# Strided softmax attention: every query attends to 16 keys per head

A Trainium2 kernel in Tile, and a series of changes to it. Each change is traced through the code, then its result is given.

The 96 heads are handled as 24 groups of four; each group's queries are loaded over SP, cast to bf16 on GpSimd (for the first three groups on GpSimd and ScalarE), and transposed by VectorE. TensorE multiplies them by `k_t`, VectorE subtracts the row maximum, ScalarE exponentiates, VectorE sums and inverts, GpSimd scales, and TensorE transposes the weights and multiplies them by `v_all`. `Program` records every step with its reads and writes, and `plan` turns these into per-lane semaphore waits inside one critical section. TensorE instead runs a loop of 13 turns with two groups each, held by the gate semaphores `turned`, `weighted` and `free`. Results are evicted into the freed query tiles, stored in runs of groups, and the last group is sent after the section.

## The reference

~~~python
import numpy as np
def setup_inputs():
    batch, heads, seq, dim = (8, 12, 1024, 64)
    return {'Q': np.random.randn(batch, heads, seq, dim).astype(np.float32), 'K': np.random.randn(batch, heads, seq, dim).astype(np.float32), 'V': np.random.randn(batch, heads, seq, dim).astype(np.float32), 'stride': 64}
def reference(Q: np.ndarray, K: np.ndarray, V: np.ndarray, stride: int) -> np.ndarray:
    batch, heads, seq, dim = Q.shape
    scale = 1.0 / np.sqrt(dim)
    result = np.zeros_like(V)
    for i in range(seq):
        attend_positions = np.arange(0, seq, stride)
        q = Q[:, :, i:i + 1, :].copy()
        k = K[:, :, attend_positions, :].copy()
        v = V[:, :, attend_positions, :].copy()
        scores = np.einsum('bhqd,bhkd->bhqk', q, k) * scale
        weights = np.exp(scores - np.max(scores, axis=-1, keepdims=True))
        weights = weights / (np.sum(weights, axis=-1, keepdims=True) + 1e-10)
        result[:, :, i, :] = np.einsum('bhqk,bhkd->bhqd', weights, v)[:, :, 0, :]
    return result.astype(np.float32)
import numpy as _np_drawn
_drawn = setup_inputs
def setup_inputs():
    _np_drawn.random.seed(228257001)
    return _drawn()
~~~

## The kernel

This version passes the check below.

~~~python
import dataclasses
import math
from contextlib import ExitStack
import concourse.bass as bass
import concourse.tile as tile
from concourse import bass_utils, mybir
from concourse._compat import with_exitstack
FP32 = mybir.dt.float32
BF16 = mybir.dt.bfloat16
I16 = mybir.dt.int16
I32 = mybir.dt.int32
AF = mybir.ActivationFunctionType
ALU = mybir.AluOpType
def _ap_with(ap: bass.AP, new_ap, extra_offset: int = 0) -> bass.AP:
    return dataclasses.replace(
        ap, ap=[list(p) for p in new_ap], offset=ap.offset + extra_offset
    )
def _copy(nc, out: bass.AP, in_: bass.AP):
    sides = [
        mybir.BassSymbolicTensorAccessPattern(
            ap=side.ap, dtype=side.dtype, bass_ap=side,
            is_dma=True, for_custom_bir_dma=True,
        )
        for side in (in_, out)
    ]
    return nc.sync.add_instruction(
        mybir.InstDMACopy(
            name=nc.get_next_instruction_name(), engine=mybir.EngineType.SP,
            ins=sides[:1], outs=sides[1:], queue="qSPDynamicHW",
            mode="Copy",
        )
    )
class Program:
    ENGINES = ("PE", "DVE", "ACT", "POOL", "SP")
    def __init__(self, nc, tc):
        self.nc, self.tc, self.ops = nc, tc, []
        self.writer, self.readers = {}, {}
    def op(self, engine, fn, reads=(), writes=(), after=(), lane=None, gate=None, gates=(), times=1, looped=False, last=False):
        i = len(self.ops)
        deps, own = set(after), set()
        for k in reads:
            deps.add(self.writer.get(k))
            own.add(self.writer.get(k))
        for k in writes:
            deps.update(self.readers.get(k, ()))
            deps.add(self.writer.get(k))
            own.add(self.writer.get(k))
        deps.discard(None)
        for k in reads:
            self.readers.setdefault(k, []).append(i)
        for k in writes:
            self.writer[k], self.readers[k] = i, []
        self.ops.append(dict(
            engine=engine, fn=fn, lane=lane or engine, deps=deps, own=own,
            gate=gate, gates=gates, times=times, last=last, looped=looped,
        ))
        return i
    def plan(self):
        known = {e: {} for e in self.ENGINES}
        before = {e: {} for e in self.ENGINES}
        signals = set()
        carriers = {}
        for i, o in enumerate(self.ops):
            if o["gate"]:
                carriers.setdefault(o["gate"], []).extend([i] * o["times"])
        def learn(e, d):
            for k, v in self.ops[d]["done"].items():
                known[e][k] = max(known[e].get(k, -1), v)
        for i, o in enumerate(self.ops):
            e, waits, gate_waits = o["engine"], [], list(o["gates"])
            for gate, n in o["gates"]:
                assert carriers[gate][n - 1] < i, (i, gate, n)
                learn(e, carriers[gate][n - 1])
            for d in sorted(o["deps"], reverse=True):
                p = self.ops[d]
                if p["lane"] == e and (e == "PE" or d not in o["own"]):
                    continue
                if known[e].get(p["lane"], -1) >= d:
                    continue
                assert not o["looped"], ("needs more gates", i, e, d, p["lane"])
                while d is not None and self.ops[d]["gate"]:
                    later = (j for j in range(d + 1, i) if self.ops[j]["lane"] == p["lane"])
                    d = next(later, None)
                if d is None:
                    raise AssertionError(("nothing behind the gate", i, e, p["gate"]))
                else:
                    waits.append(d)
                learn(e, d)
            o["waits"], o["gates"] = waits, gate_waits
            signals.update(waits)
            done = dict(known[e])
            if o["lane"] == e:
                for k, v in before[e].items():
                    done[k] = max(done.get(k, -1), v)
                before[e] = done
            done[o["lane"]] = i
            o["done"] = done
        counts = {}
        for i, o in enumerate(self.ops):
            transfer = o["lane"] != o["engine"]
            o["step"] = 16 if transfer else int(i in signals or o["engine"] == "PE" or o["last"])
            if o["gate"]:
                assert not transfer and i not in signals, (i, o)
                o["step"] = 0
            assert o["step"] or o["gate"] or not o["looped"], (i, o)
            if o["step"]:
                counts[o["lane"]] = counts.get(o["lane"], 0) + o["step"]
            o["count"] = counts.get(o["lane"], 0)
        return counts, list(carriers)
    def emit(self, loop):
        nc = self.nc
        engines = {
            "PE": nc.tensor, "DVE": nc.vector, "ACT": nc.scalar,
            "POOL": nc.gpsimd, "SP": nc.sync,
        }
        counts, names = self.plan()
        sems = {lane: nc.alloc_semaphore(f"at_{lane}") for lane in counts}
        gates = {name: nc.alloc_semaphore(f"gate_{name}") for name in names}
        with self.tc.tile_critical(no_gpsimd_drain=True):
            for e in ("ACT", "DVE", "POOL"):
                engines[e].addr_align(128, max_nops=0)
            begun = False
            for o in self.ops:
                if o["looped"]:
                    if not begun:
                        loop(sems, gates)
                        begun = True
                    continue
                for gate, n in o["gates"]:
                    assert o["engine"] == "PE" and not begun
                    engines[o["engine"]].wait_ge(gates[gate], n)
                for d in o["waits"]:
                    p = self.ops[d]
                    engines[o["engine"]].wait_ge(sems[p["lane"]], p["count"])
                r = o["fn"]()
                if o["gate"]:
                    r.then_inc(gates[o["gate"]], o["times"])
                elif o["step"]:
                    r.then_inc(sems[o["lane"]], o["step"])
            nc.sync.wait_ge(sems["ACT"], counts["ACT"])
        stores = [(sems[lane], n) for lane, n in counts.items() if lane.startswith("out")]
        return stores, [*sems.values(), *gates.values()]
@with_exitstack
def kernel_body(
    ctx: ExitStack,
    tc: tile.TileContext,
    Q: bass.AP,
    K: bass.AP,
    V: bass.AP,
    stride: int,
    out: bass.AP,
):
    nc = tc.nc
    B, H, S, D = Q.shape
    NK = S // stride
    scale = 1.0 / math.sqrt(D)
    P = 128
    HG = 4
    NG = B * H // HG
    NC = NG // 2
    SD = S * D
    TURN = 2
    assert B * H == NG * HG and S == 1024 and D == 64 and NK == 16 and NG % TURN == 0
    BUFS = 18
    RUN = 2
    assert NG % RUN == 0 and BUFS % RUN == 0
    sb = ctx.enter_context(tc.tile_pool(name="sb", bufs=1))
    ps = ctx.enter_context(tc.tile_pool(name="ps", bufs=1, space=bass.MemoryType.PSUM))
    edge = sb.tile([P, 32], FP32, name="edge")
    pairs = [sb.tile([P, RUN, 32 * D], FP32, name=f"pair{i}") for i in range(BUFS // RUN)]
    qn = [pairs[i // RUN][:, i % RUN] for i in range(BUFS)]
    k_raw = sb.tile([P, NC, D], FP32, name="k_raw")
    k_bf, k_r = [sb.tile([P, NC, D], BF16, name=f"k_half{i}") for i in range(2)]
    v_raw = sb.tile([P, NC, D], FP32, name="v_raw")
    qb = [sb.tile([P, 32 * D], BF16, name=f"qb{i}") for i in range(2)]
    qt = [sb.tile([P, 32 * D], BF16, name=f"qt{i}") for i in range(2)]
    identity = sb.tile([P, P], BF16, name="identity")
    sel = sb.tile([P, 2], FP32, name="sel")
    k_t = sb.tile([P, NG + 2, 2, 4 * NK], BF16, name="k_t")
    v_all = sb.tile([P, NG + 3, 4, D], BF16, name="v_all")
    top = [sb.tile([P, 32], FP32, name=f"top{i}") for i in range(2)]
    low = sb.tile([P, 32, NK], FP32, name="low")
    ex = [sb.tile([P, 32, NK], FP32, name=f"ex{i}") for i in range(2)]
    total = [sb.tile([P, 32], FP32, name=f"total{i}") for i in range(2)]
    rec = [sb.tile([P, 32], FP32, name=f"rec{i}") for i in range(2)]
    wt_all = sb.tile([P, 2, 32, NK], BF16, name="wt_all")
    wt = [wt_all[:, i] for i in range(2)]
    wb_all = sb.tile([P, 2, 8, P], BF16, name="wb_all")
    wb = [wb_all[:, i] for i in range(2)]
    sc_ps = [ps.tile([P, 512], FP32, name=f"sc{i}") for i in range(2)]
    tp_ps = [ps.tile([P, 8, D], BF16, name=f"tp{i}") for i in range(2)]
    o_ps = ps.tile([P, 4, 512], FP32, name="o")
    prog = Program(nc, tc)
    op = prog.op
    def load(g):
        n = 32
        op("SP", lambda: _copy(
            nc, qn[g % BUFS],
            _ap_with(Q, [[HG * SD // n, n], [1, HG * SD // n]], g * HG * SD),
        ), writes=[f"qn{g % BUFS}{h}" for h in range(2)], lane=f"q{g % BUFS}")
    kv_src = [[stride * D, P], [2 * HG * SD, NC], [1, D]]
    def load_rows(name, tile_, src, lane):
        op("SP", lambda: nc.sync.dma_start(tile_, _ap_with(src, kv_src)),
           writes=[name], lane=lane)
    load_rows("k_raw", k_raw, K, "k")
    load(0)
    load_rows("v_raw", v_raw, V, "v")
    for g in range(1, BUFS):
        load(g)
    op("POOL", lambda: nc.gpsimd.memset(identity, 0.0), writes=["identity"])
    op("POOL", lambda: nc.gpsimd.affine_select(
        out=identity, in_=identity, compare_op=ALU.not_equal, fill=1.0, base=0,
        pattern=[[-1, P]], channel_multiplier=1,
    ), reads=["identity"], writes=["identity"])
    op("DVE", lambda: nc.vector.memset(k_t, 0.0),
       writes=[f"k_t{c}{s}" for c in range(2) for s in range(4)])
    op("DVE", lambda: nc.vector.memset(wt_all, 0.0), writes=["wt0", "wt1"])
    op("DVE", lambda: nc.vector.memset(wb_all, 0.0),
       writes=[f"wb{i}{a}" for i in range(2) for a in range(2)])
    op("DVE", lambda: nc.vector.tensor_reduce(
        out=sel, in_=identity.rearrange("p (q h k) -> p h q k", h=2, k=NK),
        op=ALU.max, axis=mybir.AxisListType.XY,
    ), reads=["identity"], writes=["sel"])
    op("POOL", lambda: nc.gpsimd.memset(v_all.rearrange("p g s d -> p (g s d)").bitcast(FP32), 0.0),
       writes=[f"v{c}{a}{b}{m}" for c in range(2) for a in range(2) for b in range(2) for m in range(2)] + ["none"])
    def key_rows():
        op("ACT", lambda: nc.scalar.copy(k_bf, k_raw), reads=["k_raw"], writes=["k_bf"])
        op("DVE", lambda: nc.vector.transpose(
            k_r.rearrange("p n d -> p (n d)").bitcast(I32),
            k_bf.rearrange("p n d -> p (n d)").bitcast(I32),
        ), reads=["k_bf"], writes=["k_r"])
    def keys(c, h, engine):
        src, dst = 32 * (2 * c + h // 2), 32 * h
        col = NK * h
        fn = {"DVE": nc.vector.tensor_copy, "ACT": nc.scalar.copy}[engine]
        op(engine, lambda: fn(
            k_t[dst : dst + 32, c : NG : 2, :, col : col + NK],
            k_r[src : src + 32].rearrange(
                "p n (a k f) -> p a n f k", a=2, f=2
            )[:, h % 2],
        ), reads=["k_r"], writes=[f"k_t{c}{h}"])
    parts = (slice(0, 2), slice(2, NC))
    apart = []
    def values(c, a, b, m, engine="POOL"):
        src, dst, part = 32 * (2 * c + b), 32 * (2 * a + b), parts[m]
        fn = {"POOL": nc.gpsimd.tensor_copy, "ACT": nc.scalar.copy}[engine]
        op(engine, lambda: fn(
            v_all[dst : dst + 32, 3 + c + 2 * part.start : 3 + c + 2 * part.stop - 1 : 2, 2 * a + b],
            v_raw[src : src + 32, part],
        ), reads=["v_raw"] + apart * (engine == "POOL"), writes=[f"v{c}{a}{b}{m}"])
        if engine == "POOL":
            apart[:] = [f"v{c}{a}{b}{m}"]
    half = 16 * D
    def cast(g, shared):
        q, b = qn[g % BUFS], qb[g % 2]
        if shared:
            op("ACT", lambda: nc.scalar.copy(b[:, half:], q[:, half:]),
               reads=[f"qn{g % BUFS}1"], writes=[f"qb{g % 2}1"])
            op("POOL", lambda: nc.gpsimd.tensor_copy(out=b[:, 0:half], in_=q[:, 0:half]),
               reads=[f"qn{g % BUFS}0"] + apart, writes=[f"qb{g % 2}0"])
            apart[:] = [f"qb{g % 2}0"]
        else:
            op("POOL", lambda: nc.gpsimd.tensor_copy(out=b, in_=q),
               reads=[f"qn{g % BUFS}{h}" for h in range(2)] + apart,
               writes=[f"qb{g % 2}{h}" for h in range(2)])
            apart[:] = [f"qb{g % 2}0"]
    def transpose(g):
        k_in = {0: "0", 1: "1"}.get(g)
        words = qt[g % 2].bitcast(I32)
        if g >= NG:
            op("DVE", lambda: nc.vector.memset(edge[:, g - NG : g - NG + 1], 0.0), gate="turned")
            return
        op("DVE", lambda: nc.vector.transpose(
            _ap_with(words, [words.ap[0], [1, 2], [D, 16], [2, 32]]), qb[g % 2].bitcast(I32),
        ), reads=[f"qb{g % 2}0", f"qb{g % 2}1"] + [f"k_t{k_in}{h}" for h in range(4) if k_in],
           writes=[f"qt{g % 2}"], gate="turned")
    def score_products(g, k):
        for i in range(8):
            for f in range(2):
                r = nc.tensor.matmul(
                    sc_ps[g % 2][:, 64 * i : 64 * i + 64],
                    lhsT=_ap_with(qt[g % 2], [qt[g % 2].ap[0], [2, P]], extra_offset=2 * P * i + f),
                    rhs=k_t[:, k, f], start=f == 0, stop=f == 1,
                )
        return r
    def scores(g):
        op("PE", None, reads=[f"qt{g % 2}"] + [f"k_t{g % 2}{h}" for h in range(4)],
           writes=[f"sc{g % 2}"], gates=[("turned", g + 1)], looped=True)
    def largest(g):
        s = sc_ps[g % 2].rearrange("p (t k) -> p t k", k=NK)
        m = top[g % 2]
        op("DVE", lambda: nc.vector.tensor_reduce(
            out=m, in_=s, op=ALU.max, axis=mybir.AxisListType.X,
        ), reads=[f"sc{g % 2}"], writes=[f"top{g % 2}"])
        op("DVE", lambda: nc.vector.tensor_tensor(
            out=low, in0=s, in1=m.unsqueeze(2).to_broadcast([P, 32, NK]), op=ALU.subtract,
        ), reads=[f"sc{g % 2}", f"top{g % 2}"], writes=["low"])
    def raise_(g):
        op("ACT", lambda: nc.scalar.activation(
            out=ex[g % 2], in_=low, func=AF.Exp, bias=0.0, scale=scale,
        ), reads=["low"], writes=[f"ex{g % 2}"])
    def sums(g):
        op("DVE", lambda: nc.vector.tensor_reduce(
            out=total[g % 2], in_=ex[g % 2], op=ALU.add, axis=mybir.AxisListType.X,
        ), reads=[f"ex{g % 2}"], writes=[f"total{g % 2}"])
        op("DVE", lambda: nc.vector.reciprocal(rec[g % 2], total[g % 2]),
           reads=[f"total{g % 2}"], writes=[f"rec{g % 2}"])
    def weights(g):
        op("POOL", lambda: nc.gpsimd.tensor_tensor(
            out=wt[g % 2], in0=ex[g % 2],
            in1=rec[g % 2].unsqueeze(2).to_broadcast([P, 32, NK]), op=ALU.mult,
        ), reads=[f"ex{g % 2}", f"rec{g % 2}"] + [k for k in apart if k[0] == "v"], writes=[f"wt{g % 2}"], gate="weighted")
    def turn_products(g):
        for c in range(4):
            r = nc.tensor.transpose(
                tp_ps[g % 2][:, 2 * c : 2 * c + 2].rearrange("p a b -> p (a b)"),
                wt[g % 2][:, 8 * c : 8 * c + 8].rearrange("p t k -> p (t k)"), identity,
            )
        return r
    def turn(g):
        op("PE", None, reads=[f"wt{g % 2}", "identity"], writes=[f"tp{g % 2}"],
           gates=[("weighted", g + 1)] if g >= 0 else [], looped=True)
    def spread(g):
        for a in range(2):
            op("ACT", lambda a=a: nc.scalar.activation(
                out=wb[g % 2][:, :, 64 * a : 64 * a + 64], in_=tp_ps[g % 2],
                func=AF.Copy, scale=sel[:, a : a + 1],
            ), reads=[f"tp{g % 2}", "sel"], writes=[f"wb{g % 2}{a}"], gate="free" if a and not g else None)
    def output_products(g, k):
        for c in range(4):
            for u in range(2):
                r = nc.tensor.matmul(
                    _ap_with(
                        o_ps, [o_ps.ap[0], [128, 2], [256, 2], [1, D]],
                        extra_offset=512 * c + D * u,
                    ),
                    lhsT=wb[g % 2][:, 2 * c + u],
                    rhs=v_all[:, k].rearrange("p s d -> p (s d)"), start=True, stop=True,
                )
        return r
    def outputs(g):
        last = g == NG - 1
        op("PE", (lambda: output_products(g, g + 3)) if last else None, reads=[f"wb{g % 2}0", f"wb{g % 2}1"] + [
               f"v{g % 2}{a}{b}{int(g >= 4)}" if 0 <= g < NG else "none" for a in range(2) for b in range(2)
           ], writes=["o"], gates=[("free", g + 1)] if g >= 0 and not last else [], looped=not last)
    def evict(g):
        to = qn[g % BUFS].rearrange("p (b c x d) -> p c b (x d)", b=2, c=4, d=D)
        op("ACT", lambda: nc.scalar.copy(
            to, o_ps.rearrange("p c (b x) -> p c b x", b=2)
        ), reads=["o"], writes=[f"qn{g % BUFS}{n}" for n in range(2)], gate="free" if g < NG - 2 else None,
           last=g == NG - 1)
    def send(g, n):
        return _copy(
            nc,
            _ap_with(out, [[16 * D, P], [2 * SD, 2 * n], [1, 16 * D]], g * HG * SD),
            _ap_with(qn[g % BUFS], [pairs[0].ap[0], [1, 1], [1, 32 * n * D]]),
        )
    def store(g, n):
        op("SP", lambda: send(g, n), lane=f"out{g % BUFS // n}of{n}",
           reads=[f"qn{i % BUFS}{h}" for i in range(g, g + n) for h in range(2)])
    def idle(i):
        scores(i)
        turn(i - 2)
        outputs(i - 3)
    key_rows()
    for h in range(4):
        keys(0, h, "DVE")
    cast(0, True)
    transpose(0)
    for h in range(4):
        keys(1, h, "ACT")
    for c in range(2):
        for a in range(2):
            for b in range(2):
                values(c, a, b, 0)
    cast(1, True)
    idle(0)
    largest(0)
    raise_(0)
    transpose(1)
    idle(1)
    cast(2, True)
    sums(0)
    weights(0)
    early = dict(
        cast=(0, 1, 2), transpose=(0, 1), scores=(0, 1), largest=(0,), raise_=(0,), sums=(0,),
        weights=(0,),
    )
    small, large = [[(c, a, b, m) for c in range(2) for a in range(2) for b in range(2)] for m in range(2)]
    VALUES = {0: [(*q, "ACT") for q in large[:2]], 1: [(*q, "ACT") for q in large[2:4]]}
    VALUES.update((i + 2, [large[4 + i]]) for i in range(4))
    turns = (NG + 2) // TURN
    def queue(g):
        if g == NG - 2:
            store(g, 1)
        elif g % RUN == RUN - 1 and g < NG - 1:
            store(g - RUN + 1, RUN)
            late = BUFS + g - 2 * RUN + 1
            if BUFS <= late < NG:
                for n in range(late, late + RUN):
                    load(n)
    def at(i, stage, lag):
        g = i - lag
        if g in early.get(stage, ()):
            return
        if stage == "transpose" and 0 <= g < NG + 2:
            transpose(g)
        elif stage == "scores" and 0 <= g < NG + 2:
            scores(g)
        elif stage == "weights" and 0 <= g < NG:
            weights(g)
        elif stage == "turn" and 0 <= g < NG:
            turn(g)
        elif stage == "out" and -1 <= g < NG:
            outputs(g)
        elif stage == "spread" and 0 <= g < NG:
            spread(g)
        elif stage == "evict" and 0 <= g < NG:
            evict(g)
        elif stage == "cast" and 0 <= g < NG:
            cast(g, False)
        elif stage == "values" and g in VALUES:
            for q in VALUES[g]:
                values(*q)
        elif 0 <= g < NG and stage in stages:
            stages[stage](g)
    stages = dict(sums=sums, largest=largest, raise_=raise_, queue=queue)
    ORDER = "transpose0 cast-1 turn3 spread3 sums2 values2 weights2 out4 largest1 evict4 scores0 raise_1 queue5".split()
    for i in range(1, NG + 5):
        for step in ORDER:
            name = step.rstrip("-0123456789")
            at(i, name, int(step[len(name):]))
    def pe_stream(sems, gates):
        pe = nc.tensor
        done = sems["PE"]
        pe.sem_inc(gates["weighted"], 2)
        pe.sem_inc(gates["free"], 3)
        with pe.Fori(0, turns) as turn_:
            for j in range(TURN):
                i = turn_ * TURN + j
                pe.wait_ge(gates["turned"], j + 1)
                score_products(j, i).then_inc(done, 1)
                pe.wait_ge(gates["weighted"], j + 1)
                turn_products(j).then_inc(done, 1)
                pe.wait_ge(gates["free"], j + 1)
                output_products(j + 1, i).then_inc(done, 1)
            for name in ("turned", "weighted", "free"):
                pe.sem_inc(gates[name], -TURN)
    pending, sems = prog.emit(pe_stream)
    with tc.tile_critical(sync_engine=mybir.EngineType.Pool, no_gpsimd_drain=True) as landed:
        for sem, n in pending:
            nc.gpsimd.wait_ge(sem, n)
        nc.clear_and_free_semaphores(sems)
    tc.no_sync_barrier()
    end = send(NG - 1, 1)
    tc.declare_no_dep(end.ins, landed, reason="waits for the older stores alone")
_INS = ['Q', 'K', 'V', 'stride']
_OUTS = [((8, 12, 1024, 64), 'float32')]
_NUMBERS = {'stride': 64}
def kernel(**inputs):
    import numpy as _np
    import concourse.bacc as _bacc
    import concourse.tile as _tile
    from concourse import mybir as _mybir
    from concourse.bass_utils import run_bass_kernel_spmd as _run
    nc = _bacc.Bacc("TRN2", target_bir_lowering=False, num_devices=1)
    arrays, args = {}, []
    for name in _INS:
        if name in _NUMBERS:
            args.append(_NUMBERS[name])
            continue
        a = _np.ascontiguousarray(inputs[name])
        if a.dtype.kind in "iu":
            a = a.astype(_np.int64)
        arrays[f"in_{name}_dram"] = a
        args.append(nc.dram_tensor(f"in_{name}_dram", a.shape, _mybir.dt.from_np(a.dtype), kind="ExternalInput").ap())
    for i, (shape, dtype) in enumerate(_OUTS):
        dt = _mybir.dt.from_np(_np.dtype(dtype))
        args.append(nc.dram_tensor(f"out_{i}_dram", shape, dt, kind="ExternalOutput").ap())
    with _tile.TileContext(nc) as tc:
        kernel_body(tc, *args)
    r = _run(nc, [arrays], core_ids=[0])
    got = tuple(r.results[0][f"out_{i}_dram"] for i in range(len(_OUTS)))
    return got[0]
~~~

## The check

Each version is built for the chip and then run in the instruction-level simulator with its race detector on. The run must end, and the outputs must be finite and agree with the reference within bounds. A version can fail by a data race (a PSUM bank conflict among them), a semaphore race, a deadlock, NaN or inf, wrong values, a read of memory that it has not written, or a refusal by the build. The simulator fills memory that was never written with NaN and refuses most reads of bytes that still belong to an earlier tile. Tile gives a tile its slot at its first write; tiles of one tag take their slots in the order in which the code first writes them, while other ready work may be reordered; a deadlock over slots is found when the kernel is built.

## Change 1, to the kernel above

~~~diff
--- before.py
+++ after.py
@@ -176,8 +176,8 @@
     qt = [sb.tile([P, 32 * D], BF16, name=f"qt{i}") for i in range(2)]
     identity = sb.tile([P, P], BF16, name="identity")
     sel = sb.tile([P, 2], FP32, name="sel")
-    k_t = sb.tile([P, NG + 2, 2, 4 * NK], BF16, name="k_t")
-    v_all = sb.tile([P, NG + 3, 4, D], BF16, name="v_all")
+    k_t = sb.tile([P, NG + 4, 2, 4 * NK], BF16, name="k_t")
+    v_all = sb.tile([P, NG + 4, 4, D], BF16, name="v_all")
     top = [sb.tile([P, 32], FP32, name=f"top{i}") for i in range(2)]
     low = sb.tile([P, 32, NK], FP32, name="low")
     ex = [sb.tile([P, 32, NK], FP32, name=f"ex{i}") for i in range(2)]
@@ -200,8 +200,9 @@
         ), writes=[f"qn{g % BUFS}{h}" for h in range(2)], lane=f"q{g % BUFS}")
     kv_src = [[stride * D, P], [2 * HG * SD, NC], [1, D]]
     def load_rows(name, tile_, src, lane):
-        op("SP", lambda: nc.sync.dma_start(tile_, _ap_with(src, kv_src)),
-           writes=[name], lane=lane)
+        op("SP", lambda: _copy(
+            nc, tile_, _ap_with(src, kv_src),
+        ), writes=[name], lane=lane)
     load_rows("k_raw", k_raw, K, "k")
     load(0)
     load_rows("v_raw", v_raw, V, "v")
@@ -268,7 +269,7 @@
         k_in = {0: "0", 1: "1"}.get(g)
         words = qt[g % 2].bitcast(I32)
         if g >= NG:
-            op("DVE", lambda: nc.vector.memset(edge[:, g - NG : g - NG + 1], 0.0), gate="turned")
+            op("DVE", lambda: nc.vector.memset(edge[:, g - NG : g - NG + 1], 0.0), gate="turned", times=1 if g == NG else 3)
             return
         op("DVE", lambda: nc.vector.transpose(
             _ap_with(words, [words.ap[0], [1, 2], [D, 16], [2, 32]]), qb[g % 2].bitcast(I32),
~~~

The change pads `k_t` and `v_all` to `NG + 4` groups, issues the K and V row loads through `_copy`, and lets the last `edge` memset raise `turned` by 3. Two things are to be checked: whether every `turned` wait in `pe_stream` still stands for the transpose it needs, and whether `_copy` moves the `kv_src` rows into `k_raw` and `v_raw` with their lanes signalled on landing.

The 24 transposes and the memset for `g == NG` add 1 each to `turned`; the memset for `g == NG + 1` adds 3. All come from DVE, a strict FIFO queue, so units 1 to 25 belong to ops 0 to 24. `pe_stream` makes 13 turns of two waits and adds `-TURN` after each, so trip `i` passes once the total raised reaches `i + 1`. Trips 0 to 24 need totals 1 to 25. Trip 25 needs 26, and the total stays at 25 until the last memset takes it to 28. Each wait stands for its own op. The 2 units left meet no further wait, and the gate is in the list given to `clear_and_free_semaphores`.

`_copy` receives `tile_` and `_ap_with(src, kv_src)`, both 128 by 12 by 64 in FP32. The lanes `k` and `v` differ from `SP`, so `plan` sets a step of 16. `key_rows` and `values` list `k_raw` and `v_raw` in `reads` and wait for that count. The added groups lie under the whole-tile memsets of `k_t` and `v_all`.

Verdict: it passes the check.

Result: the version passed the check.

## Change 2, to the kernel above

~~~diff
--- before.py
+++ after.py
@@ -35,6 +35,9 @@
     def __init__(self, nc, tc):
         self.nc, self.tc, self.ops = nc, tc, []
         self.writer, self.readers = {}, {}
+        self.leads = []
+    def lead(self, engine, fn):
+        self.leads.append((engine, fn))
     def op(self, engine, fn, reads=(), writes=(), after=(), lane=None, gate=None, gates=(), times=1, looped=False, last=False):
         i = len(self.ops)
         deps, own = set(after), set()
@@ -116,7 +119,8 @@
         counts, names = self.plan()
         sems = {lane: nc.alloc_semaphore(f"at_{lane}") for lane in counts}
         gates = {name: nc.alloc_semaphore(f"gate_{name}") for name in names}
-        with self.tc.tile_critical(no_gpsimd_drain=True):
+        leads = [fn() for _, fn in self.leads]
+        with self.tc.tile_critical(sync_engine=mybir.EngineType.DVE, no_gpsimd_drain=True) as section:
             for e in ("ACT", "DVE", "POOL"):
                 engines[e].addr_align(128, max_nops=0)
             begun = False
@@ -162,13 +166,13 @@
     TURN = 2
     assert B * H == NG * HG and S == 1024 and D == 64 and NK == 16 and NG % TURN == 0
     BUFS = 18
-    RUN = 2
-    assert NG % RUN == 0 and BUFS % RUN == 0
+    RUNS = {0: 2, 2: 4, 6: 4, 10: 4, 14: 4, 18: 2, 20: 2, 22: 1}
+    ENDS = {g + n - 1: (g, n) for g, n in RUNS.items()}
     sb = ctx.enter_context(tc.tile_pool(name="sb", bufs=1))
     ps = ctx.enter_context(tc.tile_pool(name="ps", bufs=1, space=bass.MemoryType.PSUM))
     edge = sb.tile([P, 32], FP32, name="edge")
-    pairs = [sb.tile([P, RUN, 32 * D], FP32, name=f"pair{i}") for i in range(BUFS // RUN)]
-    qn = [pairs[i // RUN][:, i % RUN] for i in range(BUFS)]
+    q_all = sb.tile([P, BUFS, 32 * D], FP32, name="q_all")
+    qn = [q_all[:, i] for i in range(BUFS)]
     k_raw = sb.tile([P, NC, D], FP32, name="k_raw")
     k_bf, k_r = [sb.tile([P, NC, D], BF16, name=f"k_half{i}") for i in range(2)]
     v_raw = sb.tile([P, NC, D], FP32, name="v_raw")
@@ -202,7 +206,9 @@
     def load_rows(name, tile_, src, lane):
         op("SP", lambda: nc.sync.dma_start(tile_, _ap_with(src, kv_src)),
            writes=[name], lane=lane)
-    load_rows("k_raw", k_raw, K, "k")
+    FIRST = NC - 1
+    prog.lead("SP", lambda: nc.sync.dma_start(k_raw, _ap_with(K, kv_src)))
+    prog.lead("ACT", lambda: nc.scalar.copy(k_bf[:, 0:FIRST], k_raw[:, 0:FIRST]))
     load(0)
     load_rows("v_raw", v_raw, V, "v")
     for g in range(1, BUFS):
@@ -224,7 +230,7 @@
     op("POOL", lambda: nc.gpsimd.memset(v_all.rearrange("p g s d -> p (g s d)").bitcast(FP32), 0.0),
        writes=[f"v{c}{a}{b}{m}" for c in range(2) for a in range(2) for b in range(2) for m in range(2)] + ["none"])
     def key_rows():
-        op("ACT", lambda: nc.scalar.copy(k_bf, k_raw), reads=["k_raw"], writes=["k_bf"])
+        op("ACT", lambda: nc.scalar.copy(k_bf[:, FIRST:], k_raw[:, FIRST:]), writes=["k_bf"])
         op("DVE", lambda: nc.vector.transpose(
             k_r.rearrange("p n d -> p (n d)").bitcast(I32),
             k_bf.rearrange("p n d -> p (n d)").bitcast(I32),
@@ -353,10 +359,10 @@
         return _copy(
             nc,
             _ap_with(out, [[16 * D, P], [2 * SD, 2 * n], [1, 16 * D]], g * HG * SD),
-            _ap_with(qn[g % BUFS], [pairs[0].ap[0], [1, 1], [1, 32 * n * D]]),
+            _ap_with(qn[g % BUFS], [q_all.ap[0], [1, 1], [1, 32 * n * D]]),
         )
     def store(g, n):
-        op("SP", lambda: send(g, n), lane=f"out{g % BUFS // n}of{n}",
+        op("SP", lambda: send(g, n), lane=f"out{g % BUFS}",
            reads=[f"qn{i % BUFS}{h}" for i in range(g, g + n) for h in range(2)])
     def idle(i):
         scores(i)
@@ -390,15 +396,14 @@
     VALUES = {0: [(*q, "ACT") for q in large[:2]], 1: [(*q, "ACT") for q in large[2:4]]}
     VALUES.update((i + 2, [large[4 + i]]) for i in range(4))
     turns = (NG + 2) // TURN
+    late = list(range(BUFS, NG))
     def queue(g):
-        if g == NG - 2:
-            store(g, 1)
-        elif g % RUN == RUN - 1 and g < NG - 1:
-            store(g - RUN + 1, RUN)
-            late = BUFS + g - 2 * RUN + 1
-            if BUFS <= late < NG:
-                for n in range(late, late + RUN):
-                    load(n)
+        if g not in ENDS:
+            return
+        first, n = ENDS[g]
+        store(first, n)
+        while late and late[0] - BUFS <= g:
+            load(late.pop(0))
     def at(i, stage, lag):
         g = i - lag
         if g in early.get(stage, ()):
~~~

The change moves the K load and most of the `k_bf` copy ahead of the critical section, now synchronised on DVE, and stores from one `q_all` by `RUNS`. Two things are to be checked: whether `key_rows` reads `k_raw` and `k_bf` only after the leads finish, and whether each group is stored once, with each late load behind the store that frees its slot.

`emit` calls the leads before `tile_critical` opens, so ordinary dependency tracking orders them, and the section that uses their tiles behind them: the lead ScalarE copy reads what the K load writes and waits for its full completion. `key_rows` then copies `k_raw[:, FIRST:]`, entry 11 of the `NC` axis, also on ScalarE. The Trainium skill, page "PSUM — Partial Sum Buffer", states that ScalarE's queue is strict FIFO, so this copy follows the lead copy and the landed load. The transpose reads `k_bf`, so DVE waits for the `at_ACT` count of the second copy, with entries 0 to 10 already written ahead of it.

`RUNS` covers 0–1, 2–5, 6–9, 10–13, 14–17, 18–19, 20–21 and 22, and `send(NG - 1, 1)` covers 23: each group once, no run wrapping past slot 17. `queue(1)` stores 0–1 and loads 18 and 19; `queue(5)` stores 2–5 and loads 20 to 23. Each load writes `qn` names the store read, so SP waits for its lane. Lanes `out0` and `out2` carry two stores each, the second issued after the first was waited for.

Verdict: it passes the check.

Result: the version passed the check.

## Change 3, to the kernel above

~~~diff
--- before.py
+++ after.py
@@ -161,8 +161,8 @@
     SD = S * D
     TURN = 2
     assert B * H == NG * HG and S == 1024 and D == 64 and NK == 16 and NG % TURN == 0
-    BUFS = 18
-    RUN = 2
+    BUFS = 16
+    RUN = 4
     assert NG % RUN == 0 and BUFS % RUN == 0
     sb = ctx.enter_context(tc.tile_pool(name="sb", bufs=1))
     ps = ctx.enter_context(tc.tile_pool(name="ps", bufs=1, space=bass.MemoryType.PSUM))
~~~

The change sets `BUFS` to 16 and `RUN` to 4, so the Q tiles become four runs of four and `queue` stores and reloads in fours. Two things are to be checked: whether `queue` and the final `send` together store every group from 0 to `NG - 1`, and whether each late `load` follows the store that frees its `qn` slot.

`queue` has two storing branches. `g == NG - 2` is `g == 22` and calls `store(g, 1)`, one group. The other needs `g % RUN == RUN - 1 and g < NG - 1`, which with `RUN` 4 holds for 3, 7, 11, 15 and 19; it stores 0–3, 4–7, 8–11, 12–15 and 16–19. The next run would end at 23, which `g < NG - 1` excludes, and the final `send(NG - 1, 1)` writes only group 23. Groups 20 and 21 are stored by no line.

The late loads hold. `late` is `g + 9`: at 7 it is 16, loading 16 to 19 into slots 0 to 3 behind `store(0, 4)`; at 11 it is 20, loading 20 to 23 into slots 4 to 7 behind `store(4, 4)`. At 15 it is 24 and nothing is loaded.

So `evict(20)` and `evict(21)` leave their results in slots 4 and 5. With four heads per group, heads 80 to 87 of the output are never written, beginning at batch 6, head 8. Those 8 × 65,536 elements keep the NaN of unwritten memory.

Verdict: it produces NaN or inf.

Result: the version produced NaN or inf.

~~~text
output 0 (8, 12, 1024, 64): relative error nan (under 2e-2 is asked for); farthest at (6, 8, 0, 0): nan for 0.12836220860481262; 524288 of 6291456 elements are not finite
~~~

## Change 4, on top of change 1

~~~diff
--- before.py
+++ after.py
@@ -269,7 +269,7 @@
         k_in = {0: "0", 1: "1"}.get(g)
         words = qt[g % 2].bitcast(I32)
         if g >= NG:
-            op("DVE", lambda: nc.vector.memset(edge[:, g - NG : g - NG + 1], 0.0), gate="turned", times=1 if g == NG else 3)
+            op("DVE", lambda: nc.vector.memset(edge[:, g - NG : g - NG + 1], 0.0), gate="turned")
             return
         op("DVE", lambda: nc.vector.transpose(
             _ap_with(words, [words.ap[0], [1, 2], [D, 16], [2, 32]]), qb[g % 2].bitcast(I32),
~~~

The change drops the `times` argument from the `edge` memset, so each of the two closing memsets raises `turned` by 1, while the padded tiles and `_copy` loads stay. Two things are to be checked: whether the increments of `turned` cover every wait and decrement in `pe_stream`, and whether all groups of the padded `k_t` and `v_all` that PE reads are initialised.

With `times` at its default of 1, `turned` receives 24 units from the transposes and 2 from the `edge` memsets, 26 in all. `pe_stream` has 13 turns, each with waits for 1 and 2 and then `sem_inc(gates[name], -TURN)`. Trip `i` therefore passes when `i + 1` units have been raised, and trip 25 uses the 26th. The decrements take 13 × 2 = 26, leaving 0. DVE raises the units in its FIFO order, so each wait matches its own transpose or memset.

`score_products(j, i)` reads `k_t[:, i]` for `i` from 0 to 25. `output_products(j + 1, i)` reads `v_all[:, i]` for the same range, and the last `outputs` reads index 26. Both tiles have 28 groups and are zeroed whole by `nc.vector.memset(k_t, 0.0)` and the GpSimd memset of `v_all`. `keys` then fills `k_t` groups 0 to 23 and `values` fills `v_all` groups 3 to 26. For looped ops, `assert not o["looped"]` admits no dependency the gates leave open. Every group read is initialised.

Verdict: it passes the check.

Result: the version passed the check.

## Change 5, on top of change 1

~~~diff
--- before.py
+++ after.py
@@ -176,8 +176,8 @@
     qt = [sb.tile([P, 32 * D], BF16, name=f"qt{i}") for i in range(2)]
     identity = sb.tile([P, P], BF16, name="identity")
     sel = sb.tile([P, 2], FP32, name="sel")
-    k_t = sb.tile([P, NG + 4, 2, 4 * NK], BF16, name="k_t")
-    v_all = sb.tile([P, NG + 4, 4, D], BF16, name="v_all")
+    k_t = sb.tile([P, NG + 2, 2, 4 * NK], BF16, name="k_t")
+    v_all = sb.tile([P, NG + 3, 4, D], BF16, name="v_all")
     top = [sb.tile([P, 32], FP32, name=f"top{i}") for i in range(2)]
     low = sb.tile([P, 32, NK], FP32, name="low")
     ex = [sb.tile([P, 32, NK], FP32, name=f"ex{i}") for i in range(2)]
~~~

The change returns `k_t` to `NG + 2` groups and `v_all` to `NG + 3`, keeping the `_copy` loads and the closing memset that raises `turned` by 3. Two things are to be checked: whether every group index used by `score_products` and `output_products` stays inside `k_t` and `v_all`, and whether the `turned` count agrees with the waits and decrements in `pe_stream`.

`turns` is 13 and `TURN` is 2, so `i` in `pe_stream` runs from 0 to 25. `score_products(j, i)` indexes `k_t[:, i]`, and 26 groups give indices 0 to 25. `output_products(j + 1, i)` indexes `v_all[:, i]` up to 25, and the closing `outputs(23)` passes `g + 3`, which is 26, the last of 27 groups. On the writing side `keys` uses `c : NG : 2`, up to 23. `values` with `c` of 1 and the part ending at 12 has the slice end 3 + 1 + 24 - 1 = 27, so its last index is 26. All accesses lie inside both tiles.

`turned` receives 24 units from the transposes, 1 from the first `edge` memset and 3 from the second. Trip `i` passes at a total of `i + 1`. Only 25 units exist before the second memset, so trip 25, which needs 26, waits for it. The decrements take 26 of 28; the 2 left are waited for by nothing, and `clear_and_free_semaphores` clears the gate.

Verdict: it passes the check.

Result: the version passed the check.
